# A change to a kernel

A Trainium2 kernel in raw Bass for eight cores. Each change is traced through the code before it is run; then its result is given, and at the end why.

## The inputs

From the reference program:

~~~python
D_MODEL = 1024
BATCH = 8
SEQ = 2048
DEPTH = 1
DEC_BATCH = 128
DEC_SEQ = 8
PAST_LEN = 2048
PAGE_SIZE = 128
HEAD_DIM = 64
H_FOX = 8
H_DIFF = 4
V_DIFF = 2 * HEAD_DIM
W_FOX = H_FOX * HEAD_DIM
W_DIFF_QK = H_DIFF * 2 * HEAD_DIM
W_DIFF_V = H_DIFF * V_DIFF
D_FF = -(-8 * D_MODEL // (3 * 256)) * 256
Q_BLOCK = 128
ALPHA = (2 * DEPTH) ** 0.25
BETA = (8 * DEPTH) ** -0.25
LN_EPS = 1e-5
NEG_INF = -1e30
FORGET_BIAS_INIT = 3.0
COL_SPLITS = (W_FOX, W_FOX, W_FOX, H_FOX, W_DIFF_QK, W_DIFF_QK, W_DIFF_V, D_MODEL, D_MODEL)
D_IN = sum(COL_SPLITS)
def setup_inputs(seed: int = 0) -> dict:
    key = jax.random.key(seed)
    ks = jax.random.split(key, 40)
    n_pages = PAST_LEN // PAGE_SIZE
    n_used = DEC_BATCH * n_pages
    n_phys = (5 * n_used) // 4
    def nrm(k, shape, scale=1.0):
        return jax.random.normal(k, shape, jnp.float32) * scale
    page_table = jax.random.permutation(ks[0], n_phys)[:n_used].reshape(DEC_BATCH, n_pages).astype(jnp.int32)
    return {
        "x_prompt": nrm(ks[1], (BATCH, SEQ, D_MODEL)),
        "x_sample": nrm(ks[2], (DEC_BATCH, DEC_SEQ, D_MODEL)),
        "c_prompt": nrm(ks[3], (BATCH, D_MODEL)),
        "c_sample": nrm(ks[4], (DEC_BATCH, D_MODEL)),
        "cache_k_fox": nrm(ks[5], (DEPTH, n_phys, PAGE_SIZE, H_FOX, HEAD_DIM)),
        "cache_v_fox": nrm(ks[6], (DEPTH, n_phys, PAGE_SIZE, H_FOX, HEAD_DIM)),
        "cache_logf_fox": jax.nn.log_sigmoid(FORGET_BIAS_INIT + nrm(ks[7], (DEPTH, n_phys, PAGE_SIZE, H_FOX))),
        "cache_k_diff": nrm(ks[8], (DEPTH, n_phys, PAGE_SIZE, H_DIFF, 2, HEAD_DIM)),
        "cache_v_diff": nrm(ks[9], (DEPTH, n_phys, PAGE_SIZE, H_DIFF, V_DIFF)),
        "page_table": page_table,
        "w_ada": nrm(ks[10], (DEPTH, D_MODEL, 6 * D_MODEL), 0.5 * D_MODEL ** -0.5),
        "b_ada": nrm(ks[11], (DEPTH, 6 * D_MODEL), 0.01),
        "w_in": nrm(ks[12], (DEPTH, D_MODEL, D_IN), D_MODEL ** -0.5),
        "b_forget": FORGET_BIAS_INIT + nrm(ks[13], (DEPTH, H_FOX), 0.1),
        "lambda_q1": nrm(ks[14], (DEPTH, HEAD_DIM), 0.1),
        "lambda_k1": nrm(ks[15], (DEPTH, HEAD_DIM), 0.1),
        "lambda_q2": nrm(ks[16], (DEPTH, HEAD_DIM), 0.1),
        "lambda_k2": nrm(ks[17], (DEPTH, HEAD_DIM), 0.1),
        "subln_gain": 1.0 + nrm(ks[18], (DEPTH, V_DIFF), 0.02),
        "w_branch_a": nrm(ks[19], (DEPTH, W_FOX, D_MODEL), BETA * W_FOX ** -0.5),
        "w_branch_b": nrm(ks[20], (DEPTH, W_DIFF_V, D_MODEL), BETA * W_DIFF_V ** -0.5),
        "w_out": nrm(ks[21], (DEPTH, D_MODEL, D_MODEL), BETA * D_MODEL ** -0.5),
        "ln1_gain": 1.0 + nrm(ks[22], (DEPTH, D_MODEL), 0.02),
        "ln1_bias": nrm(ks[23], (DEPTH, D_MODEL), 0.02),
        "w_ffn_gate": nrm(ks[24], (DEPTH, D_MODEL, D_FF), BETA * D_MODEL ** -0.5),
        "w_ffn_up": nrm(ks[25], (DEPTH, D_MODEL, D_FF), BETA * D_MODEL ** -0.5),
        "w_ffn_down": nrm(ks[26], (DEPTH, D_FF, D_MODEL), BETA * D_FF ** -0.5),
        "ln2_gain": 1.0 + nrm(ks[27], (DEPTH, D_MODEL), 0.02),
        "ln2_bias": nrm(ks[28], (DEPTH, D_MODEL), 0.02),
    }
~~~

## The kernel

This version passes the check below. Parts that the changes do not touch are left out, as marked.

~~~python
from contextlib import ExitStack
import numpy as np
import concourse.bass as bass
import concourse.mybir as mybir
from concourse.bass_utils import run_bass_kernel_spmd
F32 = mybir.dt.float32
BF16 = mybir.dt.bfloat16
I32 = mybir.dt.int32
AF = mybir.ActivationFunctionType
ALU = mybir.AluOpType
AX = mybir.AxisListType
NCORES = 8
D = 1024
KC = 8
T = 2048
DFF = 2816
FC = 22
DIN = 5128
NR = 17
# ... lines 20 to 24 left out
SH1, SC1 = 0, 8
G1, SH2, SC2, G2 = 0, 1024, 2048, 3072
NW, NP = 5, 7
LAG = 3
NPT = 4
# ... lines 30 to 48 stand in the diff
        t += dt
        done += w * dt
# ... lines 51 to 54 left out
    for ph, i, dt, w in LENGTHS:
        e = share[(ph, i)]
        while n < 128 and e >= t0 + (t1 - t0) * n / 127:
            at.setdefault((ph, i), []).append(ITEMS[n])
# ... lines 59 to 65 stand in the diff
        self.sem = nc.alloc_semaphore(name)
        self.n = 0
        self.at = {}
        self.last = None
    def up(self, *event, by=1):
        self.n += by
        self.at[event] = self.n
        self.last = event
        return self.sem, by
    def alias(self, *event):
        self.at[event] = self.n
# ... lines 77 to 86 left out
    def wait_ge(self, count, *event):
        value = count.at[event]
        if value > self.passed.get(count, 0):
            self.passed[count] = value
            self.eng.wait_ge(count.sem, value)
# ... lines 92 to 107 left out
        self.scalar_tensor_tensor, self.reciprocal, self.reduce_sum = eng.scalar_tensor_tensor, eng.reciprocal, eng.reduce_sum
# ... lines 109 to 113 left out
def build_program(n_phys):
# ... lines 115 to 130 left out
    w_fg = din("w_fg", [D, DFF]); w_fu = din("w_fu", [D, DFF]); w_fd = din("w_fd", [DFF, D])
# ... lines 132 to 137 left out
    mod = nc.dram_tensor("mod", [NR, 4 * D], F32, kind="Internal").ap()
    zkeep = nc.dram_tensor("zkeep", [T, D], F32, kind="Internal").ap()
# ... lines 140 to 164 stand in the diff
            te = e + 1e-3 * (k + 1)
# ... lines 166 to 172 left out
    ORDER = []
    for n, (use, free, x) in enumerate(WUSE):
        ORDER.append((max(use - WLEAD, WUSE[n - NW][1] if n >= NW else -1e6), 0, x))
    for n, (use, x) in enumerate(PUSE):
        ORDER.append((max(use - PLEAD, ss_at[(n - NP) // 4] if n >= NP else -1e6), 1, ("keys", n)))
# ... lines 178 to 190 stand in the diff
    pslot = lambda n: n % NP
    STAGE = {}
    for ph in (P1F, P1D):
        for nm, b in ph:
# ... lines 195 to 202 left out
            if nm[0] == "V":
                for t in [] if s else range(16):
                    STAGE[(base, t)] = len(STAGE)
                if s or ph is P1F:
# ... lines 207 to 213 stand in the diff
    es = ExitStack()
    with es:
# ... lines 216 to 221 left out
        modT = sb("modT", [128, 16, NR]); badaT = sb("badaT", [128, 16])
# ... lines 223 to 234 left out
        r3 = sb("r3", [128, 8 * 2176], BF16)
        r4 = sb("r4", [128, 8192], BF16)
        rp = sb("rp", [128, NP * 2048 + 2048 + 4096 + 2048 + 1024 + 2048], BF16)
        rv = sb("rv", [128, 3072], BF16)
        oS = sb("oS", [128, 1024])
        wr = [sb(f"wr{i}", [128, 2048], BF16) for i in range(NW)]
        psall = es.enter_context(nc.psum_tensor("ps", [128, 4096], F32))
        psum = [psall[:, i * 512:(i + 1) * 512] for i in range(8)]
        r1f, r3f, r4f = (r[:, :].bitcast(F32) for r in (r1, r3, r4))
        QT = r1[:, 0:16384].rearrange("p (k t) -> p k t", t=T)
        oTs = r1[:, 16384:17408].rearrange("p (k t) -> p k t", t=128)
# ... lines 246 to 257 left out
        KT = r2[:, 0:8192].rearrange("p (k t) -> p k t", t=T)
# ... lines 259 to 261 left out
        def aT(f):
            if f < 8:
                return r2[:, f * 2048:(f + 1) * 2048]
            if f < 11:
# ... lines 266 to 279 stand in the diff
        stage = [r4f[:, 2048 + i * 512:2560 + i * 512] for i in range(4)]
        xsn = r4f[:, 2048:3072].rearrange("p (k t) -> p k t", t=128); xst = r4f[:, 3072:4096].rearrange("p (k t) -> p k t", t=128)
        PT = [r4[:, i * 1024:(i + 1) * 1024].rearrange("p (x q) -> p x q", q=512) for i in range(NPT)]
# ... lines 283 to 289 left out
        sg = [r4f[:, 3072 + i * 512:3584 + i * 512] for i in range(2)]
# ... lines 291 to 294 left out
        QBD = rp[:, o:o + 2048].rearrange("p (k s c) -> p k s c", s=16, c=16); o += 2048
        biasAll = rp[:, o:o + 4096].bitcast(F32).rearrange("p (h b g) -> p h b g", b=16, g=16); o += 4096
        PTnew = rp[:, o:o + 2048].rearrange("p (b c) -> p b c", c=128); mTs = rp[:, o:o + 1024].rearrange("p (k t) -> p k t", t=128); o += 2048
        PTs = [rp[:, o + i * 512:o + i * 512 + 512].rearrange("p (j c) -> p j c", c=128) for i in range(2)]; o += 1024
        tmpS = [rp[:, o + i * 1024:o + (i + 1) * 1024].bitcast(F32) for i in range(2)]
        oAs = rp[:, o:o + 1024]; sqs = rp[:, o + 1024:o + 2048].bitcast(F32)
        gts = rp[:, 0:4096].bitcast(F32).rearrange("p (f t) -> p f t", t=128)
        abs_ = [rp[:, 4096 + i * 2048:6144 + i * 2048].rearrange("p (k n) -> p k n", n=256) for i in range(4)]
# ... lines 303 to 308 stand in the diff
        osel = rv[0:16, 1024:2048].bitcast(F32); Vs = rv[:, 2048:3072]
        aTs = rv[:, 0:FC * 128].rearrange("p (f t) -> p f t", t=128)
        zs = oS[:, :]
        accS, pgsum = ident_f, tri_f
        filled = Count(nc, "psum_filled")
        by_act = Count(nc, "written_by_act"); by_dve = Count(nc, "written_by_dve"); by_pool = Count(nc, "written_by_pool")
# ... lines 315 to 320 stand in the diff
        st_out = [Count(nc, f"stage_stored{i}") for i in range(4)]; lf_out = Count(nc, "logf_stored")
        ba_got = [Count(nc, f"bada_in_slot{i}") for i in range(2)]; mod_out = [Count(nc, f"mod_stored{i}") for i in range(2)]
        o_got = Count(nc, "sample_o_moved"); g_out = [Count(nc, f"gate_stored{i}") for i in range(4)]; g_back = Count(nc, "gates_back")
        xt_got = [Count(nc, f"x_in_slot{i}") for i in range(4)]; z_out = [Count(nc, f"z_stored{i}") for i in range(4)]
# ... lines 325 to 331 stand in the diff
        def ps(*key):
            return psum[bank.get(key, 3)]
        def even(i):
            return i % 2 == 0
        RINGS = {"g": (0, 2, 3, 4, 5, 6, 7), "s": (4, 5, 6, 7), "o": (0, 2, 3)}
        def pe_program(pe):
            held, turn, ring_now = {}, {"g": 0, "s": 0, "o": 0}, ["g"]
            def fill(ring, freed, *key):
                b = RINGS[ring][turn[ring] % len(RINGS[ring])]
                turn[ring] += 1
                if b in held:
                    pe.wait_ge(held[b][0], *held[b][1])
                held[b] = (freed, key)
                bank[key] = b
                return psum[b]
# ... lines 347 to 357 left out
            def w512(*x):
                return weights(*x)[:, :].rearrange("p (k n) -> p k n", n=512)
            def accumulate(out, pairs):
                for i, (l, r) in enumerate(pairs):
                    ins = pe.matmul(out, lhsT=l, rhs=r, start=(i == 0), stop=(i == len(pairs) - 1))
                return ins
            def done(*x):
                filled.alias("done", *x)
# ... lines 366 to 403 left out
            def tail(n):
# ... lines 405 to 410 left out
                if 2 <= n < 6:
# ... lines 412 to 415 left out
                    for q in range(2):
                        for br in range(2):
                            c0 = (2 * q + br) * 128
                            ins = accumulate(p_[:, c0:c0 + 128], [(w[:, 4 * br + k, q * 128:(q + 1) * 128], oTs[:, 4 * br + k, :]) for k in range(4)])
                    ins.then_inc(*filled.up("br", S, n - 2))
# ... lines 421 to 427 stand in the diff
                    back(S)
            def items(ph, i):
                for n in AT.get((ph, i), ()):
                    if n < 128 and even(n):
                        score(n // 2)
                    elif n < 128:
                        values(n // 2)
                    elif n == 128:
                        select(15)
# ... lines 437 to 451 stand in the diff
                if nm[0] != "V":
                    w = w256(nm, b)
# ... lines 454 to 468 stand in the diff
                    for t in (list(range(16)) if prompt else []) + ([S] if sample else []):
# ... lines 470 to 512 left out
            def attend(X):
                nm = "AB"[X]
                V = Vf if X == 0 else Vd
# ... lines 516 to 525 left out
                for i in range(len(PAIRS) + LAG):
# ... lines 527 to 561 left out
                    ins.then_inc(*filled.up("v", X, i))
                    if kb == last:
# ... lines 564 to 571 stand in the diff
                ring_now[0] = "g"
            def rows(b):
                w = w256("ada", b)
                p_ = single(by_dve, "rows", b)
                accumulate(p_[0:NR, 0:256], [(cT[:, k, :], w[:, k, :]) for k in range(KC)]).then_inc(*filled.up("rows", b))
                done("ada", b)
# ... lines 578 to 607 left out
            def outproj(t):
                for h in range(2):
# ... lines 610 to 614 left out
                    if t == 15:
                        done("WO", 2 * h)
# ... lines 617 to 641 stand in the diff
# ... lines 642 to 659 left out
        def act_program(act):
# ... lines 661 to 669 left out
            def items(ph, i):
                for n in AT.get((ph, i), ()):
                    u = n // 2
                    if n < 128 and even(n):
                        act.wait_ge(by_dve, "sadd", u)
                        if u >= 2:
                            act.wait_ge(filled, "pv", u - 2)
                            act.wait_ge(by_dve, "psum", u - 2)
                        act.activation(out=PTs[u % 2], in_=tmpS[u % 2].rearrange("p (j c) -> p j c", c=128), func=AF.Exp).then_inc(*by_act.up("sexp", u))
                    elif (n < 128 and u % 4 == 0 and u) or n == 128:
                        b = u // 4 - 1
                        act.wait_ge(filled, "sel", b)
                        if b:
                            act.wait_ge(o_got, b - 1)
                        act.copy(out=osel, in_=ps("sel", b)[0:16, :]).then_inc(*by_act.up("sel", b))
                    elif n == 130:
                        act.wait_ge(filled, "oTs")
                        act.copy(out=oTs, in_=ps("oTs")[:, :].bitcast(BF16).rearrange("p (k t) -> p k t", t=128)).then_inc(*by_act.up("oTs"))
                    elif n == 136:
                        normal(S, zs)
                    elif n == 137:
                        features(S)
# ... lines 692 to 701 left out
            def features(t):
                act.wait_ge(filled, "h2T", t)
                out = oTs if t == S else QT[:, :, t * 128:(t + 1) * 128]
                act.copy(out=out, in_=ps("h2T", t)[:, :].bitcast(BF16).rearrange("p (k t) -> p k t", t=128)).then_inc(*by_act.up("h2T", t))
# ... lines 706 to 711 stand in the diff
# ... lines 712 to 743 left out
                                     in_=ps("bias", hf, q)[:, :].rearrange("p (q b g) -> p q b g", b=8, g=16)).then_inc(*by_act.up("bias", hf, q))
# ... lines 745 to 748 left out
            def attend(X):
                for i in range(len(PAIRS) + LAG):
                    if i < len(PAIRS):
# ... lines 752 to 760 left out
                        else:
                            b = bank.get(("e", X, i, 0), 4)
                            act.activation(out=PT[i % NPT][:, :, j0 * 128:512],
                                           in_=psall[:, b * 512:(b + 2) * 512].rearrange("p (x q) -> p x q", q=512)[:, :, 0:(4 - j0) * 128], func=AF.Exp,
                                           bias=biasD[:, c, kb, p:p + 1], scale=1.0).then_inc(*by_act.up("e", X, i, 1))
                            by_act.alias("e", X, i, 0)
# ... lines 767 to 776 stand in the diff
# ... lines 777 to 788 left out
            def branch(i):
                p, c = i // 4, i % 4
                for f in (2 * p, 2 * p + 1):
# ... lines 792 to 797 left out
                    if c == 3:
                        for br in range(2):
# ... lines 800 to 803 left out
# ... lines 804 to 825 stand in the diff
                items("1f", i)
# ... lines 827 to 846 left out
        def dve_program(dve):
            def own():
                dve.wait_ge(by_dve, *by_dve.last)
            v3 = lambda ap: ap.rearrange("p (s q) -> p s q", q=8)
            hq = lambda ap: ap.rearrange("p j (h q) -> p j h q", q=8)
            def items(ph, i):
                for n in AT.get((ph, i), ()):
                    u = n // 2
                    b, pg = u // 4, u % 4
# ... lines 856 to 861 stand in the diff
                            dve.wait_ge(by_act, "bias", 1, 1)
                        if u >= 2:
                            dve.wait_ge(by_act, "sexp", u - 2)
                        dve.tensor_tensor(out=hq(tv[:, :, 0:64]), in0=hq(sv[:, :, 0:64]),
                                          in1=biasAll[:, :, b, pg * 4:pg * 4 + 4].rearrange("p h g -> p g h").unsqueeze(3).to_broadcast([128, 4, 8, 8]), op=ALU.add)
                        dve.tensor_tensor(out=hq(tv[:, :, 64:128]), in0=hq(sv[:, :, 64:128]),
# ... lines 868 to 891 stand in the diff
                dve.reciprocal(out=small[:, 40:41], in_=ps("rl", b)[:, 0:1]).then_inc(*by_dve.up("rl", b))
# ... lines 893 to 982 left out
            def affine(t, z, tmp, out, G, B_):
# ... lines 984 to 993 stand in the diff
# ... lines 994 to 1090 left out
            def attend(X):
# ... lines 1092 to 1143 left out
                for i in range(len(PAIRS) + LAG):
# ... lines 1145 to 1156 left out
                    if kb == 4 * c + 3:
                        dve.wait_ge(filled, "o", X, c, p)
                        own()
                        if X == 0:
                            finish_fox(c, p)
                            if p == 3:
                                by_dve.alias("oAB", X, c)
# ... lines 1164 to 1171 stand in the diff
# ... lines 1172 to 1181 left out
            def rows(b):
                dve.wait_ge(filled, "rows", b)
                dve.wait_ge(ba_got[b % 2], b)
                if b >= 10:
                    dve.wait_ge(mod_out[b % 2], b - 2)
                dve.tensor_tensor(out=mrow[b % 2], in0=ps("rows", b)[0:NR, 0:256], in1=badab[b % 2], op=ALU.add).then_inc(*by_dve.up("rows", b))
            def branch(i):
                p, c = i // 4, i % 4
                for f in (2 * p, 2 * p + 1):
# ... lines 1191 to 1199 left out
                    dve.tensor_tensor(out=mT[:, f, c * 512:(c + 1) * 512], in0=gtmp[0], in1=gtmp[1], op=ALU.add).then_inc(*by_dve.up("m", f, c))
            def gate_up(f):
# ... lines 1202 to 1215 stand in the diff
                dve.wait_ge(zt_got[n % 4], t)
# ... lines 1217 to 1228 left out
            def down():
# ... lines 1230 to 1232 left out
                for t in ZTILES:
                    if t == S:
                        dve.wait_ge(bcf_got, "g2s")
# ... lines 1236 to 1241 stand in the diff
            dve.wait_ge(by_pool, "tri")
# ... lines 1243 to 1257 left out
            dve.wait_ge(by_act, "lam_exp")
# ... lines 1259 to 1271 stand in the diff
            dve.tensor_tensor(out=four(xst), in0=four(xsn), in1=row(SC1), op=ALU.mult).then_inc(*by_dve.up("hTs0"))
# ... lines 1273 to 1326 left out
        def pool_program(pool):
# ... lines 1328 to 1356 left out
            def rows(w, r0, nr, c0, ncols):
                return w[r0:r0 + nr, c0:c0 + ncols].rearrange("(k p) n -> p k n", p=128)
            def gather(out, table, index):
                return pool.indirect_dma_start(out=out, out_offset=None, in_=table, in_offset=bass.IndirectOffsetOnAxis(ap=index, axis=0))
            for x in ORDER:
# ... lines 1362 to 1374 left out
                if x[0] == "ABs":
                    if x[1] == 0:
                        pool.wait_ge(filled, "pv", 63)
# ... lines 1378 to 1383 stand in the diff
                        pool.wait_ge(filled, "h2T", S)
                    pool.dma_start(out=wd[:, f:f + 2, :], in_=rows(w_fd, f * 128, 256, 0, D)).then_inc(*wd_got.up("all", by=16))
# ... lines 1386 to 1416 left out
        def sp_program(sp):
# ... lines 1418 to 1421 left out
            def items(ph, i):
                for n in AT.get((ph, i), ()):
                    u = n // 2
                    if (n < 128 and n % 2 and u % 4 == 0 and u) or n == 128:
                        b = u // 4 - 1
                        sp.wait_ge(by_act, "sel", b)
                        sp.dma_start(out=oS[8 * b:8 * b + 8, 0:512], in_=osel[0:8, :]).then_inc(*o_got.up(b, 0, by=16))
                        sp.dma_start(out=oS[8 * b:8 * b + 8, 512:1024], in_=osel[8:16, :]).then_inc(*o_got.up(b, by=16))
                    if n == 129:
                        sp.wait_ge(filled, "pv", 63)
                        for x in range(12, 16):
                            sp.wait_ge(g_out[x % 4], x)
                        sp.dma_start(out=gts, in_=gkeep.rearrange("f p t -> p f t")).then_inc(*g_back.up("all", by=16))
                    if n == 134:
                        sp.wait_ge(filled, "br", S, 3)
                        for dst, src in ((sc2s, by_token(SC2)), (Gs, every_row(ln1g)), (Bs, every_row(ln1b)), (g1s, by_token(G1)), (sh2s, by_token(SH2))):
                            sp.dma_start(out=dst, in_=src).then_inc(*bcs_got.up("sc2", by=16))
                    if n == 130:
                        sp.wait_ge(by_dve, "oAs")
                        sp.dma_start(out=zs, in_=xs_in).then_inc(*xs2_got.up("xs", by=16))
# ... lines 1442 to 1449 left out
            sp.dma_start(out=badaT[:, :], in_=b_adaT).then_inc(*consts.up("all", by=16))
            for c in range(4):
# ... lines 1452 to 1458 stand in the diff
                        sp.wait_ge(by_act if even(k) else by_dve, "hT", (i - NX) // 8, k)
# ... lines 1460 to 1491 left out
            for i, (c, p, kb) in enumerate(PAIRS):
                if kb == 4 * c + 3:
                    b = 8 + 4 * c + p
                    if b < 23:
# ... lines 1496 to 1507 stand in the diff
                    for f in (i // 4 * 2, i // 4 * 2 + 1):
# ... lines 1509 to 1527 left out
            for t in range(16):
                sp.wait_ge(by_act, "zn", t)
                sp.dma_start(out=zkeep[t * 128:(t + 1) * 128, :], in_=xt[t % 4]).then_inc(*z_out[t % 4].up(t, by=16))
# ... lines 1531 to 1536 stand in the diff
            sp.dma_start(out=g2b, in_=every_row(mod[0:1, G2:G2 + D])).then_inc(*bcf_got.up("g2", by=16))
            def load_z(n):
                t = ZTILES[n]
                if n >= 4:
# ... lines 1541 to 1547 stand in the diff
# ... lines 1548 to 1615 left out
    return tuple(np.ascontiguousarray(o.astype(np.float32)) for o in outs)
~~~

## The check

Each version is built for the chip and then run in the instruction-level simulator with its race detector on. The run must end, and the outputs must be finite and agree with the reference within bounds. A version can fail by a data race, a semaphore race, a deadlock, NaN or inf, wrong values, a read of memory that it has not written, or a refusal by the build. The simulator fills memory that was never written with NaN and refuses most reads of bytes that still belong to an earlier tile.

## Change 1, to the kernel above

~~~diff
--- before.py
+++ after.py
@@ -30,19 +30,20 @@
 NX = 16
 S = "S"
 PAIRS = [(c, p, kb) for c in range(4) for p in range(4) for kb in range(4 * c + 4)]
-STEP = {i: n for n, i in enumerate(i for i, (c, p, kb) in enumerate(PAIRS) if kb % 4 == 2)}
+STEP = ({i: n for n, i in enumerate(i for i, (c, p, kb) in enumerate(PAIRS) if kb % 4 == 2)},
+        {i: n for n, i in enumerate(i for i, (c, p, kb) in enumerate(PAIRS) if kb == 4 * c + 3)})
 P1F = [("QA", 0), ("QA", 1), ("QBs", 0), ("QBs", 1), ("KBs", 0), ("KBs", 1), ("VBs", 0), ("KA", 0), ("KA", 1), ("VA", 0)]
 P1D = [("QB", 0), ("QB", 1), ("KB", 0), ("KB", 1), ("VB", 0)]
 LENGTHS = ([("1f", i, {"Q": 16, "K": 16, "V": 20}[n[0]] if n[-1] != "s" else 2, 0.6) for i, (n, _) in enumerate(P1F)]
-           + [("2f", i, 5.5, 0.8) for i in range(40)]
+           + [("2f", i, 5.5, 0.65) for i in range(40)]
            + [("1d", i, 15, 0.6) for i in range(5)]
-           + [("2d", i, 5, 1.0) for i in range(40)]
+           + [("2d", i, 5 * (i // 4 + 1), 1.0) for i in range(16)]
            + [("3", i, 14, 0.9) for i in range(16)]
            + [("4", i, 10, 0.5) for i in range(16)]
-           + [("F", i, 16, 0) for i in range(22)])
-FIRST_ITEM, LAST_ITEM = ("1f", 7), ("4", 5)
+           + [("F", i, 4, 0.75) for i in range(88)])
+FIRST_ITEM, LAST_ITEM = ("1f", 7), ("F", 39)
 ITEMS = [0] + [n for u in range(1, 64) for n in (2 * u, 2 * u - 1)] + [127]
-LATE = {6: [128], 7: [129], 8: [130], 9: [131, 132], 10: [133, 134], 12: [135, 136], 14: [137]}
+LATE = {40: [128], 42: [129], 44: [130], 45: [131, 132], 46: [133, 134], 50: [135, 136], 53: [137]}
 def make_plan():
     t, done, at, ends, share = 0.0, 0.0, {}, {}, {}
     for ph, i, dt, w in LENGTHS:
@@ -59,7 +60,7 @@
             n += 1
     assert n == 128
     for i in LATE:
-        at[("4", i)] = LATE[i]
+        at[("F", i)] = LATE[i]
     return at, ends
 class Count:
     def __init__(self, nc, name):
@@ -140,25 +141,26 @@
     gkeep = nc.dram_tensor("gkeep", [16, 128, 128], F32, kind="Internal").ap()
     AT, ENDS = make_plan()
     WLEAD, PLEAD = 50.0, 26.0
+    ADA = (4, 0, 5, 1, 6, 2, 7, 3)
     TURN = (3, 5)
     def blocks_of(ph, i):
         if ph == "1f" or ph == "1d":
             nm, b = (P1F if ph == "1f" else P1D)[i]
             return [(nm, 0), (nm, 1)] if nm[0] == "V" else [(nm, b)]
         if ph == "2f":
-            return [("ada", 8 + 4 * c + p) for n, (c, p, kb) in enumerate(PAIRS) if STEP.get(n) == i and kb == 4 * c + 2]
+            return [("ada", 8 + 4 * c + p) for n, (c, p, kb) in enumerate(PAIRS) if STEP[0].get(n) == i and kb == 4 * c + 2]
         if ph == "3":
             return [("GA", i // 4), ("GB", i // 4), ("AB", i // 4)] if i % 4 == 0 else []
         if ph == "4":
             return [("WO", n) for n in range(4)] if i == 0 else []
         if ph == "F":
-            return [("FG", i // 2), ("FU", i // 2)] if i % 2 == 0 else []
+            return [("FG", i // 8), ("FU", i // 8)] if i % 8 == 0 else []
         return []
-    WUSE = [(-100.0 + n, -99.0 + n, ("ada", b)) for n, b in enumerate((4, 5, 6, 7, 0, 1, 2, 3))]
+    WUSE = [(-100.0 + n, -99.0 + n, ("ada", b)) for n, b in enumerate(ADA)]
     PUSE, pv_at, ss_at = [], {}, {}
     for ph, i, dt, _ in LENGTHS:
         e = ENDS[(ph, i)]
-        held = dt * (4 if ph == "3" else 16 if ph == "4" else 2 if ph == "F" else 1)
+        held = dt * (4 if ph == "3" else 16 if ph == "4" else 8 if ph == "F" else 1)
         if ph != "2f":
             WUSE += [(e - dt, e - dt + held, x) for x in blocks_of(ph, i)]
         for k, n in enumerate(AT.get((ph, i), ())):
@@ -178,13 +180,15 @@
         ORDER.append((max(pv_at[n // 4] - PLEAD, pv_at[(n - NP) // 4] if n >= NP else -1e6), 1, ("vals", n)))
     for x in range(4):
         ORDER.append((pv_at[63] + 1, 2, ("ABs", x)))
+        ORDER.append((pv_at[63] + 2, 2, ("WOs", x)))
     for x in range(11):
-        ORDER.append((ENDS[("F", x + 2)], 2, ("WD", x)))
+        ORDER.append((ENDS[("F", 56 + 2 * x)], 2, ("WD", x)))
+        ORDER.append((ENDS[("F", 87)] + 1 + x, 2, ("late", x)))
     ORDER.sort(key=lambda o: o[0])
     ORDER = [o[2] for o in ORDER]
     WPLACE = {}
     for x in ORDER:
-        if x[0] not in ("keys", "vals", "ABs", "WD"):
+        if x[0] not in ("keys", "vals", "ABs", "WOs", "WD", "late"):
             WPLACE[x] = len(WPLACE)
     WLIST = list(WPLACE)
     wslot = lambda *x: WPLACE[x] % NW
@@ -207,7 +211,7 @@
                     STAGE[(base, S)] = len(STAGE)
     STAGED = list(STAGE)
     GATED = [(f, c) for p in range(4) for c in range(4) for f in (2 * p, 2 * p + 1)]
-    SWILIST = [(f, c) for f in range(FC) for c in (0, 1, 2, 3, S)]
+    SWILIST = [(f, c) for f in range(FC) for c in range(4)]
     SWIGLU = {x: n for n, x in enumerate(SWILIST)}
     ZTILES = list(range(16)) + [S]
     ZTURN = {t: n for n, t in enumerate(ZTILES)}
@@ -266,14 +270,14 @@
                 return r4[:, (f - 8) * 2048:(f - 7) * 2048]
             if f < 19:
                 return r3[:, (f - 11) * 2048:(f - 10) * 2048]
-            late = [wslot("FG", 10), wslot("FU", 10)]
             gone = [wslot("FG", 9), wslot("FU", 9)]
-            spare = [i for i in range(NW) if i not in late + gone]
+            spare = [i for i in range(NW) if i not in lslot + gone]
             return wr[(spare + gone)[f - 19]][:, :]
         hT = r3[:, 0:16384].rearrange("p (k t) -> p k t", t=T)
         hTs = r3[:, 16384:17408].rearrange("p (k t) -> p k t", t=128)
         xt = [r3f[:, i * 1024:(i + 1) * 1024] for i in range(4)]
         g1b, Gb, Bb, sc2b = (r3f[:, 4096 + i * 1024:5120 + i * 1024] for i in range(4))
+        lslot = [wslot("FG", 10), wslot("FU", 10)]
         Agb, Abb, g2n, b2n = (r1f[:, i * 1024:(i + 1) * 1024] for i in range(4))
         zt = [r1f[:, 4096 + i * 1024:5120 + i * 1024] for i in range(4)]
         xin = [r2[:, :].bitcast(F32)[:, i * 512:(i + 1) * 512] for i in range(NX)]
@@ -303,6 +307,8 @@
         g1s, Gs, Bs, sc2s, sh2s = (rp[:, 4096 + i * 2048:6144 + i * 2048].bitcast(F32) for i in range(5))
         h2bs = rp[:, 14336:15360]; ltmps = [rp[:, 16384 + i * 1024:17408 + i * 1024].bitcast(F32) for i in range(2)]
         htmps = rp[:, 18432:20480].bitcast(F32)
+        wos = [r3[:, 8192 + i * 2048:10240 + i * 2048].rearrange("p (k n) -> p k n", n=512) for i in range(4)]
+        sgl = [rp[:, 24576 + i * 512:25088 + i * 512].bitcast(F32).rearrange("p (f t) -> p f t", t=128) for i in range(2)]
         wd = rp[:, 0:FC * 1024].rearrange("p (f d) -> p f d", d=1024)
         g2b = rp[:, FC * 1024:FC * 1024 + 2048].bitcast(F32)
         om = rv[:, 0:1024].bitcast(F32); KsT = rv[:, 0:1024].rearrange("p (k t) -> p k t", t=128)
@@ -315,6 +321,7 @@
         w_got = [Count(nc, f"weights_in_slot{i}") for i in range(NW)]
         k_got = [Count(nc, f"keys_in_slot{i}") for i in range(NP)]; v_got = [Count(nc, f"values_in_slot{i}") for i in range(NP)]
         wd_got = Count(nc, "down_weights_landed"); ab_got = Count(nc, "sample_branch_weights_landed")
+        wos_got = Count(nc, "sample_out_weights_landed"); late_got = Count(nc, "sample_ffn_weights_landed")
         consts = Count(nc, "constants_landed"); conds = Count(nc, "conditions_landed"); ptabs = Count(nc, "page_table_landed")
         wfa_got = Count(nc, "wfa_landed"); lg_got = Count(nc, "past_logf_landed")
         x_got = [Count(nc, f"xT_in_slot{i}") for i in range(NX)]; xs_got = Count(nc, "xsT_landed")
@@ -325,7 +332,7 @@
         bc_got = Count(nc, "rows_landed"); bc2_got = Count(nc, "rows_landed_late"); bcs_got = Count(nc, "sample_rows_landed")
         bcf_got = Count(nc, "ffn_rows_landed"); zt_got = [Count(nc, f"z_in_slot{i}") for i in range(4)]
         y_out = [Count(nc, f"y_stored{i}") for i in range(4)]; ys_out = Count(nc, "ys_stored"); xs2_got = Count(nc, "xs_landed")
-        every = [filled, by_act, by_dve, by_pool, *w_got, *k_got, *v_got, wd_got, ab_got, consts, conds, ptabs, wfa_got, lg_got, *x_got, xs_got, *st_out,
+        every = [filled, by_act, by_dve, by_pool, *w_got, *k_got, *v_got, wd_got, ab_got, wos_got, late_got, consts, conds, ptabs, wfa_got, lg_got, *x_got, xs_got, *st_out,
                  lf_out, *ba_got, *mod_out, o_got, *g_out, g_back, *xt_got, *z_out, bc_got, bc2_got, bcs_got, bcf_got, *zt_got, *y_out,
                  ys_out, xs2_got]
         bank = {}
@@ -421,7 +428,8 @@
                 if n in (6, 7):
                     h = n - 6
                     pe.wait_ge(by_dve, "mTs", 3)
-                    ws = [w512("WO", 2 * h + i) for i in range(2)]
+                    pe.wait_ge(wos_got, "all")
+                    ws = wos[2 * h:2 * h + 2]
                     p_ = fill("g", by_dve, "out", S, h)
                     accumulate(p_[:, :], [(mTs[:, k, :], ws[k // 4][:, k % 4, :]) for k in range(8)]).then_inc(*filled.up("out", S, h))
                 if n == 8:
@@ -437,15 +445,15 @@
                     else:
                         tail(n - 129)
             pe.wait_ge(by_dve, "cT")
-            p_ = fill("g", by_dve, "modT")
-            for b in (4, 5, 6, 7, 0, 1, 2, 3):
+            for b in ADA:
                 w = w256("ada", b)
+                if b >= 4:
+                    p_ = fill("g", by_dve, "modT", b % 4)
                 for q in range(2):
-                    i = (SC1 if b >= 4 else SH1) + 2 * (b % 4) + q
+                    i = 2 * (b < 4) + q
                     ins = accumulate(p_[:, i * NR:(i + 1) * NR], [(w[:, k, q * 128:(q + 1) * 128], cT[:, k, :]) for k in range(KC)])
                 ins.then_inc(*filled.up("ada", b))
                 done("ada", b)
-            filled.alias("modT")
             def project(ph, i):
                 nm, b = (P1F if ph == "1f" else P1D)[i]
                 base, sample, prompt = nm[0:2], ph == "1f", nm[-1] != "s"
@@ -454,15 +462,15 @@
                     for c in (list(range(4)) if prompt else []) + ([S] if sample else []):
                         if c == S:
                             pe.wait_ge(by_dve, "hTs")
-                        else:
-                            pe.wait_ge(by_act, "hT", c, 6)
-                            pe.wait_ge(by_dve, "hT", c, 7)
                         h, n = (hTs, 128) if c == S else (hT[:, :, c * 512:(c + 1) * 512], 512)
                         for f in (2 * b, 2 * b + 1):
                             who = by_dve if (c == S and nm[0] == "Q") or (nm[0] == "Q" and not even(f)) else by_act
                             p_ = fill("g", who, base, f, c)
-                            accumulate(p_[:, 0:n], [(w[:, k, (f % 2) * 128:(f % 2 + 1) * 128], h[:, k, :]) for k in range(KC)]).then_inc(
-                                *filled.up(base, f, c))
+                            for k in range(KC):
+                                if c != S:
+                                    pe.wait_ge(by_act if even(k) else by_dve, "hT", c, k)
+                                ins = pe.matmul(p_[:, 0:n], lhsT=w[:, k, (f % 2) * 128:(f % 2 + 1) * 128], rhs=h[:, k, :], start=k == 0, stop=k == KC - 1)
+                            ins.then_inc(*filled.up(base, f, c))
                     done(nm, b)
                 else:
                     ws = [w512(nm, x) for x in range(2)]
@@ -564,8 +572,8 @@
                         filled.alias("o", X, c, p)
                         if X == 0:
                             rows(8 + c * 4 + p)
-                    if i in STEP:
-                        items("2f" if X == 0 else "2d", STEP[i])
+                    if i in STEP[X]:
+                        items("2f" if X == 0 else "2d", STEP[X][i])
                     if c and p == 0 and kb == TURN[X]:
                         turned(c - 1)
                 turned(3)
@@ -617,25 +625,39 @@
                         done("WO", 2 * h + 1)
             def gate_up(f):
                 ws, q = (w256("FG", f // 2), w256("FU", f // 2)), slice((f % 2) * 128, (f % 2 + 1) * 128)
-                for c in (0, 1, 2, 3, S):
-                    h, n = (oTs, 128) if c == S else (QT[:, :, c * 512:(c + 1) * 512], 512)
+                for c in range(4):
                     if f == 0:
-                        pe.wait_ge(by_act, "h2T", S if c == S else 4 * c + 3)
+                        pe.wait_ge(by_act, "h2T", 4 * c + 3)
                     for x in range(2):
                         p_ = fill("g", (by_act, by_dve)[x], "gu", f, c, x)
-                        accumulate(p_[:, 0:n], [(ws[x][:, k, q], h[:, k, :]) for k in range(KC)]).then_inc(*filled.up("gu", f, c, x))
-                if f % 2:
-                    done("FG", f // 2)
-                    done("FU", f // 2)
+                        accumulate(p_[:, :], [(ws[x][:, k, q], QT[:, k, c * 512:(c + 1) * 512]) for k in range(KC)]).then_inc(*filled.up("gu", f, c, x))
+                    if f % 2 and c == 3:
+                        done("FG", f // 2)
+                        done("FU", f // 2)
+                    items("F", 4 * f + c)
+            def late_gate_up(x):
+                pe.wait_ge(late_got, x)
+                pe.wait_ge(by_act, "h2T", S)
+                p_ = fill("g", by_dve, "late", x)
+                for i in range(2):
+                    for g in range(2):
+                        w = wr[lslot[g]][:, :].rearrange("p (k n) -> p k n", n=256)
+                        ins = accumulate(p_[:, (2 * i + g) * 128:(2 * i + g + 1) * 128], [(w[:, k, i * 128:(i + 1) * 128], oTs[:, k, :]) for k in range(KC)])
+                ins.then_inc(*filled.up("late", x))
             def down():
                 for t in ZTILES:
                     for h in range(2):
                         if h == 0:
                             pe.wait_ge(wd_got, "all")
-                            pe.wait_ge(by_dve, "a", FC - 1, S if t == S else t // 4)
+                            if t == S:
+                                pe.wait_ge(by_dve, "late", 10)
+                            else:
+                                pe.wait_ge(by_dve, "a", FC - 1, t // 4)
                         p_ = fill("g", by_dve, "down", t, h)
                         accumulate(p_[:, :], [((aTs[:, f, :] if t == S else aT(f)[:, t * 128:(t + 1) * 128]), wd[:, f, h * 512:(h + 1) * 512])
                                               for f in range(FC)]).then_inc(*filled.up("down", t, h))
+                    if t != S and t < 11:
+                        late_gate_up(t)
             for i in range(len(P1F)):
                 project("1f", i)
                 items("1f", i)
@@ -706,6 +728,7 @@
             def h_by_features(c):
                 for k in range(0, KC, 2):
                     i = c * 8 + k
+                    act.wait_ge(by_dve, "modT", k // 2)
                     act.wait_ge(x_got[i % NX], c, k)
                     act.activation(out=hT[:, k, c * 512:(c + 1) * 512], in_=xin[i % NX], func=AF.Identity, bias=modT[:, SH1 + k, 0:1],
                                    scale=modT[:, SC1 + k, 0:1]).then_inc(*by_act.up("hT", c, k))
@@ -767,10 +790,10 @@
                     if i < LAG:
                         continue
                     c, p, kb = PAIRS[i - LAG]
-                    if i - LAG in STEP:
-                        items("2f" if X == 0 else "2d", STEP[i - LAG])
                     if X and kb == 3 and i > LAG + 3:
                         inverse_rms(*PAIRS[i - LAG - 4][0:2])
+                    if i - LAG in STEP[X]:
+                        items("2f" if X == 0 else "2d", STEP[X][i - LAG])
                     if c and p == 0 and kb == TURN[X]:
                         turned(X, c - 1)
                 if X:
@@ -804,22 +827,27 @@
                             act.activation(out=gst[n % 4], in_=ps("gate", f, S, br)[:, 0:128], func=AF.Tanh, scale=0.5).then_inc(
                                 *by_act.up("gate", f, S, br))
             def gate_up(f):
-                for c in (0, 1, 2, 3, S):
+                for c in range(4):
                     u = SWIGLU[(f, c)]
-                    n = 128 if c == S else 512
                     act.wait_ge(filled, "gu", f, c, 0)
                     if u >= 2:
                         act.wait_ge(by_dve, "a", *SWILIST[u - 2])
                     if u == 0:
                         for x in range(12, 16):
                             act.wait_ge(g_out[x % 4], x)
-                    act.activation(out=sg[u % 2][:, 0:n], in_=ps("gu", f, c, 0)[:, 0:n], func=AF.Silu).then_inc(*by_act.up("gu", f, c, 0))
+                    act.activation(out=sg[u % 2], in_=ps("gu", f, c, 0)[:, :], func=AF.Silu).then_inc(*by_act.up("gu", f, c, 0))
+                    items("F", 4 * f + c)
             def down():
                 for t in ZTILES:
+                    if t != S and t < 11:
+                        act.wait_ge(filled, "late", t)
+                        if t >= 2:
+                            act.wait_ge(by_dve, "late", t - 2)
+                        act.activation(out=sgl[t % 2], in_=ps("late", t)[:, :].rearrange("p (f x t) -> p f x t", x=2, t=128)[:, :, 0, :], func=AF.Silu).then_inc(
+                            *by_act.up("late", t))
                     deviation(20 + 4 * (ZTURN[t] % 2), "ln2", t)
             act.wait_ge(by_dve, "lam_sum")
             act.activation(out=small[:, 2:4], in_=small[:, 0:2], func=AF.Exp).then_inc(*by_act.up("lam_exp"))
-            act.wait_ge(by_dve, "modT")
             h_by_features(0)
             for i in range(len(P1F)):
                 project("1f", i)
@@ -856,6 +884,8 @@
                     if n < 128 and even(n):
                         tv = tmpS[u % 2].rearrange("p (j c) -> p j c", c=128)
                         sv = ps("sadd", u)[:, :].rearrange("p (j c) -> p j c", c=128)
+                        if u:
+                            add_up(u - 1)
                         dve.wait_ge(filled, "ss", u)
                         if u == 0:
                             own()
@@ -868,24 +898,31 @@
                                           in1=alibS[:, pg * 4:pg * 4 + 4, :].unsqueeze(3).to_broadcast([128, 4, 8, 8]), op=ALU.add).then_inc(
                             *by_dve.up("sadd", u))
                     elif n < 128:
-                        by_key = PTs[u % 2].rearrange("p j c -> p c j")
-                        dve.wait_ge(by_act, "sexp", u)
-                        if pg == 0:
-                            if b:
-                                dve.wait_ge(filled, "acc", b - 1)
-                            dve.reduce_sum(out=accS[:, :], in_=by_key, axis=AX.X).then_inc(*by_dve.up("psum", u))
-                        else:
-                            own()
-                            dve.reduce_sum(out=pgsum[:, :], in_=by_key, axis=AX.X).then_inc(*by_dve.up("pgsum", u))
-                            own()
-                            dve.tensor_tensor(out=accS[:, :], in0=accS[:, :], in1=pgsum[:, :], op=ALU.add).then_inc(*by_dve.up("psum", u))
+                        if u == 63:
+                            add_up(u)
                         if pg == 3:
-                            dve.wait_ge(by_dve, "PTnew", 7)
-                            own()
-                            dve.tensor_tensor(out=accS[:, :], in0=accS[:, :], in1=PTnew[:, b, :], op=ALU.add).then_inc(*by_dve.up("psum", u))
                             normalize(b)
                     elif n >= 129:
                         tail(n - 129)
+            def add_up(u):
+                b, pg, by_key = u // 4, u % 4, PTs[u % 2].rearrange("p j c -> p c j")
+                dve.wait_ge(by_act, "sexp", u)
+                if pg == 0:
+                    if b:
+                        dve.wait_ge(filled, "acc", b - 1)
+                    else:
+                        own()
+                        dve.wait_ge(by_act, "bias", 1, 1)
+                    dve.reduce_sum(out=accS[:, :], in_=by_key, axis=AX.X).then_inc(*by_dve.up("psum", u))
+                else:
+                    own()
+                    dve.reduce_sum(out=pgsum[:, :], in_=by_key, axis=AX.X).then_inc(*by_dve.up("pgsum", u))
+                    own()
+                    dve.tensor_tensor(out=accS[:, :], in0=accS[:, :], in1=pgsum[:, :], op=ALU.add).then_inc(*by_dve.up("psum", u))
+                if pg == 3:
+                    dve.wait_ge(by_dve, "PTnew", 7)
+                    own()
+                    dve.tensor_tensor(out=accS[:, :], in0=accS[:, :], in1=PTnew[:, b, :], op=ALU.add).then_inc(*by_dve.up("psum", u))
             def normalize(b):
                 dve.wait_ge(filled, "acc", b)
                 own()
@@ -984,10 +1021,12 @@
                 scaled(16 if t == S else 4 * (t % 2), z, tmp, out, G, B_, "h2G", "h2", "ln1", t)
             def h_by_features(c):
                 for k in range(1, KC, 2):
-                    i = c * 8 + k
-                    dve.wait_ge(x_got[i % NX], c, k)
-                    dve.tensor_scalar(out=hT[:, k, c * 512:(c + 1) * 512], in0=xin[i % NX], scalar1=modT[:, SC1 + k, 0:1], scalar2=modT[:, SH1 + k, 0:1],
-                                      op0=ALU.mult, op1=ALU.add).then_inc(*by_dve.up("hT", c, k))
+                    h_tile(c, k)
+            def h_tile(c, k):
+                i = c * 8 + k
+                dve.wait_ge(x_got[i % NX], c, k)
+                dve.tensor_scalar(out=hT[:, k, c * 512:(c + 1) * 512], in0=xin[i % NX], scalar1=modT[:, SC1 + k, 0:1], scalar2=modT[:, SH1 + k, 0:1],
+                                  op0=ALU.mult, op1=ALU.add).then_inc(*by_dve.up("hT", c, k))
             def project(ph, i):
                 nm, b = (P1F if ph == "1f" else P1D)[i]
                 base, sample, prompt = nm[0:2], ph == "1f", nm[-1] != "s"
@@ -1164,8 +1203,8 @@
                             rows(8 + c * 4 + p)
                         else:
                             finish_diff(c, p)
-                    if i - LAG in STEP:
-                        items("2f" if X == 0 else "2d", STEP[i - LAG])
+                    if i - LAG in STEP[X]:
+                        items("2f" if X == 0 else "2d", STEP[X][i - LAG])
                     if X and kb == 2 and i > LAG + 2:
                         squares(*PAIRS[i - LAG - 3][0:2])
                     if c and p == 0 and kb == TURN[X]:
@@ -1202,14 +1241,17 @@
                 if f == 11:
                     for t in range(12, 16):
                         dve.wait_ge(z_out[t % 4], t)
-                for c in (0, 1, 2, 3, S):
+                for c in range(4):
                     u = SWIGLU[(f, c)]
-                    n = 128 if c == S else 512
-                    out = aTs[:, f, :] if c == S else aT(f)[:, c * 512:(c + 1) * 512]
                     dve.wait_ge(filled, "gu", f, c, 1)
                     dve.wait_ge(by_act, "gu", f, c, 0)
-                    dve.tensor_tensor(out=out, in0=ps("gu", f, c, 1)[:, 0:n], in1=sg[u % 2][:, 0:n], op=ALU.mult).then_inc(*by_dve.up("a", f, c))
+                    dve.tensor_tensor(out=aT(f)[:, c * 512:(c + 1) * 512], in0=ps("gu", f, c, 1)[:, :], in1=sg[u % 2], op=ALU.mult).then_inc(*by_dve.up("a", f, c))
                     by_dve.alias("gu", f, c, 1)
+                    items("F", 4 * f + c)
+            def late_gate_up(x):
+                dve.wait_ge(by_act, "late", x)
+                dve.tensor_tensor(out=aTs[:, 2 * x:2 * x + 2, :], in0=ps("late", x)[:, :].rearrange("p (f x t) -> p f x t", x=2, t=128)[:, :, 1, :],
+                                  in1=sgl[x % 2], op=ALU.mult).then_inc(*by_dve.up("late", x))
             def sum2(t):
                 n = ZTURN[t]
                 z = zt[n % 4]
@@ -1236,6 +1278,8 @@
                     sum2(t)
                     z = zt[ZTURN[t] % 4]
                     scaled(20 + 4 * (ZTURN[t] % 2), z, z, z, g2n, b2n, "zg", "y", "ln2", t)
+                    if t != S and t < 11:
+                        late_gate_up(t)
             dve.memset(QBD[:, :, :, :], 0.0).then_inc(*by_dve.up("zeros"))
             dve.wait_ge(conds, "c")
             dve.tensor_copy(out=cT[:, :, :], in_=ccf).then_inc(*by_dve.up("cT"))
@@ -1259,13 +1303,16 @@
             dve.tensor_tensor(out=small[:, 4:5], in0=small[:, 3:4], in1=small[:, 2:3], op=ALU.subtract).then_inc(*by_dve.up("lam_diff"))
             own()
             dve.tensor_scalar_add(out=lamc[:, 0:1], in0=small[:, 4:5], scalar1=-LAMBDA_INIT).then_inc(*by_dve.up("lamc"))
-            dve.wait_ge(filled, "modT")
-            dve.tensor_tensor(out=modT[:, :, :], in0=ps("modT")[:, 0:16 * NR].rearrange("p (i r) -> p i r", r=NR),
-                              in1=badaT[:, :].unsqueeze(2).to_broadcast([128, 16, NR]), op=ALU.add).then_inc(*by_dve.up("mod_sum"))
-            own()
-            dve.tensor_scalar_add(out=modT[:, 8:16, :], in0=modT[:, 8:16, :], scalar1=1.0).then_inc(*by_dve.up("modT"))
-            own()
-            h_by_features(0)
+            for q in range(4):
+                dve.wait_ge(filled, "ada", q)
+                sc, sh = slice(SC1 + 2 * q, SC1 + 2 * q + 2), slice(SH1 + 2 * q, SH1 + 2 * q + 2)
+                p_ = ps("modT", q)[:, 0:4 * NR].rearrange("p (i r) -> p i r", r=NR)
+                dve.scalar_tensor_tensor(out=modT[:, sc, :], in0=p_[:, 0:2, :], scalar=1.0, in1=badaT[:, sc].unsqueeze(2).to_broadcast([128, 2, NR]), op0=ALU.add,
+                                         op1=ALU.add)
+                dve.tensor_tensor(out=modT[:, sh, :], in0=p_[:, 2:4, :], in1=badaT[:, sh].unsqueeze(2).to_broadcast([128, 2, NR]), op=ALU.add).then_inc(
+                    *by_dve.up("modT", q))
+                own()
+                h_tile(0, 2 * q + 1)
             dve.wait_ge(xs_got, "xsT")
             four = lambda ap: ap.rearrange("p k (b q) -> p k b q", q=8)
             row = lambda i: modT[:, i:i + 8, 1:NR].unsqueeze(3).to_broadcast([128, 8, 16, 8])
@@ -1378,6 +1425,20 @@
                     for br, w in ((0, w_ba), (1, w_bb)):
                         pool.dma_start(out=abs_[x[1]][:, 4 * br:4 * br + 4, :], in_=rows(w, 0, 512, x[1] * 256, 256)).then_inc(*ab_got.up("all", by=16))
                     continue
+                if x[0] == "WOs":
+                    if x[1] == 0:
+                        pool.wait_ge(by_dve, "h2", 15)
+                    pool.dma_start(out=wos[x[1]], in_=rows(w_out, (x[1] % 2) * 512, 512, (x[1] // 2) * 512, 512)).then_inc(*wos_got.up("all", by=16))
+                    continue
+                if x[0] == "late":
+                    if x[1] == 0:
+                        pool.wait_ge(filled, "done", "FU", 10)
+                    else:
+                        pool.wait_ge(filled, "late", x[1] - 1)
+                    for g, w in ((0, w_fg), (1, w_fu)):
+                        pool.dma_start(out=wr[lslot[g]][:, :].rearrange("p (k n) -> p k n", n=256), in_=rows(w, 0, D, x[1] * 256, 256)).then_inc(
+                            *late_got.up(x[1], by=16))
+                    continue
                 if x[0] == "WD":
                     f = 2 * x[1]
                     if f == 0:
@@ -1452,7 +1513,7 @@
                 for k in range(KC):
                     i = c * 8 + k
                     if i == 4:
-                        sp.wait_ge(filled, "ada", 0)
+                        sp.wait_ge(filled, "ada", 5)
                     if i == 8:
                         sp.wait_ge(filled, "ada", 2)
                     if i >= NX:
@@ -1496,12 +1557,12 @@
                         load_bias(b + 1)
                     sp.wait_ge(by_dve, "rows", b)
                     sp.dma_start(out=mod[:, (b - 8) * 256:(b - 7) * 256], in_=mrow[b % 2]).then_inc(*mod_out[b % 2].up(b, by=16))
-                if i in STEP:
-                    items("2f", STEP[i])
+                if i in STEP[0]:
+                    items("2f", STEP[0][i])
             for i in range(len(P1D)):
                 project("1d", i)
                 items("1d", i)
-            for i in range(40):
+            for i in range(16):
                 items("2d", i)
             for i in range(16):
                 if i % 4 == 3:
@@ -1531,6 +1592,8 @@
                 if t + 3 < 16:
                     load_x(t + 3)
                 items("4", t)
+            for n in range(88):
+                items("F", n)
             sp.wait_ge(by_dve, "h2", S)
             sp.wait_ge(by_act, "zn", S)
             sp.wait_ge(filled, "h2T", S)
@@ -1541,7 +1604,7 @@
                     sp.wait_ge(y_out[n % 4], ZTILES[n - 4])
                 src = zs if t == S else zkeep[t * 128:(t + 1) * 128, :]
                 sp.dma_start(out=zt[n % 4], in_=src).then_inc(*zt_got[n % 4].up(t, by=16))
-            sp.wait_ge(filled, "gu", FC - 1, S, 1)
+            sp.wait_ge(filled, "gu", FC - 1, 3, 1)
             load_z(0)
             for dst, src in ((Agb, ln1g), (Abb, ln1b), (g2n, ln2g), (b2n, ln2b)):
                 sp.dma_start(out=dst, in_=every_row(src)).then_inc(*bcf_got.up("all", by=16))
~~~

### Trace

1. Hunks, in order.
- Constants: `STEP` becomes a pair of dicts; the "2d" phase has 16 steps and "F" has 88; items end at ("F", 39); the tail 128..137 sits at F40..F53.
- Plan: `ADA` order, `FG`/`FU` blocks every 8 F steps, Pool entries "WOs" and "late", `WD` later.
- Lists and views: `SWILIST` without S; new `lslot`, `wos` (r3), `sgl` (rp); semaphores `wos_got`, `late_got`.
- PE: four modT banks, a wait per k on hT, `wos` in the tail, items in `gate_up`, `late_gate_up`.
- ACT: wait on modT per pair, items after `inverse_rms`, Silu for late.
- DVE: `add_up` moved to the next score, modT in four parts, late product.
- Pool: two new loads. SP: x gates, F items, wait on `gu` (21,3,1).

2. modT. `fill("g", by_dve, "modT", b % 4)` runs for b = 4, 5, 6, 7, so there are four different ring banks; b = 0..3 reuse the open `p_`. For q = 0: b = 4 writes columns 0..33 and b = 0 writes 34..67. DVE waits `filled, "ada", q`, the later of the two, and reads `p_[:, 0:2]` as scale and `p_[:, 2:4]` as shift. The next PE write goes to another bank, so there is no collision. The four accumulations in one bank follow one another and each finishes first, so a start clears no open group. `scalar_tensor_tensor` has one PSUM input and one SBUF input, which is legal; (p + 1) + bada equals the old sum. Each release key ("modT", q) exists on `by_dve`.

3. Does ACT or DVE read modT too early? ACT has k = 0, 2, 4, 6 and waits modT 0, 1, 2, 3; columns SC1+k and SH1+k are the first of pair q. DVE runs `own()` and then `h_tile(0, 2 * q + 1)`, the second of the pair. The scale instruction has no increment of its own, but the shift instruction follows it on the strict FIFO of VectorE. The same shape serves `sadd`. For xst all of modT is needed, and the last `own()` covers q = 3. Closed.

4. SP gates: i = 4 waits `ada` 5, the third fill, and i = 8 waits `ada` 2, the sixth. PE's ada matmuls need only cT and weights. DVE needs x tile 5 only after modT 2. No cycle.

5. PE per-k waits. Even k waits `by_act`, odd k `by_dve`, in all four chunks, before the matmul that reads that k. The group stays open in its own bank while PE waits; the first has start, the eighth stop, and `then_inc` is on the last. Later projections follow these in PE order.

6. Item order is 0, 2, 1, 4, 3 .. 126, 125, 127. DVE: score 0; score 1 runs `add_up(0)` and then sadd 1; values 0; score 2 runs `add_up(1)`. Middle, u = 4: `add_up(3)` sets psum 3; values 3 normalizes batch 0 after `acc` 0; score 5 runs `add_up(4)`, which waits `acc` 0. Last: score 63 sums 62, then values 63 sums 63 and normalizes 15. ACT's sexp u waits psum u-2, done at score u-1. `add_up(u - 1)` waits sexp u-1, issued one item earlier. No cycle, and every u is summed once.

7. Is accS, an alias of `ident_f`, overwritten too early, now that the first sum is an item sooner? The new branch runs `own()` and waits `by_act, "bias", 1, 1`. The other readers of `ident_f` and `tri_f` are among lines left out. This stays a residual risk and not a finding.

8. "2d" steps. `STEP[1]` has 16 entries at kb = 4c+3, matching 16 plan steps with dt 5, 10, 15, 20, and SP walks 16. DVE runs `finish_diff(c, p)` and then items. For c = 0 the step is kb = 3, where ACT also has `inverse_rms`; it now precedes the items, so ACT does not sit in an item wait while DVE could need that result. PE issues the pair's last value matmul before its items, so DVE's wait on "o" is met. Several items at once keep the same sequence on each engine. Closed.

9. Pool order. `pv_at[63]` is about the end of F39, so ABs falls near F40.25 and WOs near F40.5. FG5 is at F27.5, FG6 at F35.5, FU6 at the start of F40 (slot of FG4, freed there), FG7 at F43.5. Thus f = 10 to 13 have their weights ahead of the ABs wait on `pv` 63, which PE reaches at F39. WD0 at the end of F56 waits `h2T` S, issued at F53; FU8 at the start of F56 is before it. FG10 and FU10 are at F67.5 and F72, and late comes after F87. No cycle shows.

10. `wos` covers r3 columns 8192..16383, the bytes of `g1b, Gb, Bb, sc2b` and of aT(15..18). The load waits `h2` 15, the end of the affine reads. PE waits all 64 counts of `wos_got`; `ws[k // 4][:, k % 4, :]` is rows 128k and columns 512h, as loaded. The read is at F50, and aT(15) is written from F60 after `gu` (15,0,1), a later `filled` value. Closed.

11. F tail. `done` for FG and FU comes at f odd, c = 3, with `filled` already at `gu` (f,3,1). PE emits gu, ACT Silu, DVE product, then items on each, so an item wait never precedes the work it needs. aTs (rv columns 0..2815) overlaps osel and Vs, but its first write is now the late product, after the whole tail.

12. Late weights. Slots of FG10 and FU10 reload after `done` FU 10. aT(19..21) uses the other three: FU8's slot at f = 19, FG9's at 20 and FU9's at 21, each finished earlier. For x, both DMAs bring `late_got` to 32(x+1); load x waits `late` x-1, so loads on this semaphore do not overlap between blocks. The bank holds gate0, up0, gate1, up1 of 128 columns each; ACT takes index 0, DVE index 1, and DVE waits ACT, so the bank is never read by both at once. Shapes are [128, 2, 128] throughout.

13. `sgl` is rp 24576..25599; rp ends at 14336+2048+4096+2048+1024+2048 = 25600. g2b ends at 24576. The old `sqs`/`tmpS[1]` users precede h2T S. ACT waits late t-2 before reuse. In `down`, PE issues down t and then late t; ACT does late t and then deviation t; DVE does sum2 t, scaled, late t. PE at S waits late 10, so all 22 features are written. SP overwrites QT in r1 after `gu` (21,3,1), while late reads oTs at 16384..17407, beyond zt's end at 16384.

14. No printed fault remains. The riskiest new access is the `wos` load into r3, closed by `pool.wait_ge(by_dve, "h2", 15)` before it and by the later `gu` wait after it. The unseen readers of the constants under accS and the readers of changed event names in omitted lines keep some doubt. The forecast is a pass.

Verdict before the run: it passes the check (chance of passing: 79 in 100).

### Result

The version passed the check.

## Why change 1 passed

A near version failed with a data race:

~~~text
PsumBankConflict: PSUM bank conflict (core 0): PE WRITE(ps) and the earlier DVE READ(ps) both use PSUM bank 0, partitions 0-31, and nothing orders them: the earlier instruction is DVE instruction #15 and engine PE is only synchronized with DVE instructions through #2.
Prior Instruction I-14862 : DVE TensorTensor out=[dt.float32@modT_set:[[272, 128], [1, 34]]] in=[dt.float32@ps_set:[[4096, 128], [1, 34]], dt.float32@badaT_set:[[16, 128], [1, 2], [0, 17]]] op=AluOpType.add  update:S[written_by_dve]++1
[cut]
~~~

From that version to this one (the hunks that bear on the fault; one other is left out):

~~~diff
--- before.py
+++ after.py
@@ -446,13 +446,13 @@
                         tail(n - 129)
             pe.wait_ge(by_dve, "cT")
-            p_ = fill("g", by_dve, "modT")
             for b in ADA:
                 w = w256("ada", b)
+                if b >= 4:
+                    p_ = fill("g", by_dve, "modT", b % 4)
                 for q in range(2):
-                    i = (SC1 if b >= 4 else SH1) + 2 * (b % 4) + q
+                    i = 2 * (b < 4) + q
                     ins = accumulate(p_[:, i * NR:(i + 1) * NR], [(w[:, k, q * 128:(q + 1) * 128], cT[:, k, :]) for k in range(KC)])
                 ins.then_inc(*filled.up("ada", b))
                 done("ada", b)
-            filled.alias("modT")
             def project(ph, i):
                 nm, b = (P1F if ph == "1f" else P1D)[i]
@@ -1307,12 +1307,11 @@
                 dve.wait_ge(filled, "ada", q)
                 sc, sh = slice(SC1 + 2 * q, SC1 + 2 * q + 2), slice(SH1 + 2 * q, SH1 + 2 * q + 2)
-                p_ = ps("modT")[:, 0:16 * NR].rearrange("p (i r) -> p i r", r=NR)
-                dve.scalar_tensor_tensor(out=modT[:, sc, :], in0=p_[:, sc, :], scalar=1.0, in1=badaT[:, sc].unsqueeze(2).to_broadcast([128, 2, NR]), op0=ALU.add,
+                p_ = ps("modT", q)[:, 0:4 * NR].rearrange("p (i r) -> p i r", r=NR)
+                dve.scalar_tensor_tensor(out=modT[:, sc, :], in0=p_[:, 0:2, :], scalar=1.0, in1=badaT[:, sc].unsqueeze(2).to_broadcast([128, 2, NR]), op0=ALU.add,
                                          op1=ALU.add)
-                dve.tensor_tensor(out=modT[:, sh, :], in0=p_[:, sh, :], in1=badaT[:, sh].unsqueeze(2).to_broadcast([128, 2, NR]), op=ALU.add).then_inc(
+                dve.tensor_tensor(out=modT[:, sh, :], in0=p_[:, 2:4, :], in1=badaT[:, sh].unsqueeze(2).to_broadcast([128, 2, NR]), op=ALU.add).then_inc(
                     *by_dve.up("modT", q))
                 own()
                 h_tile(0, 2 * q + 1)
-            by_dve.alias("modT")
             dve.wait_ge(xs_got, "xsT")
             four = lambda ap: ap.rearrange("p k (b q) -> p k b q", q=8)
~~~

The place most likely to break is the modT set-up, where PE still writes modT sums while DVE already reads the first ones. Here `p_ = fill("g", by_dve, "modT", b % 4)` opens a new bank for each pair. The "g" ring has seven different banks, so b = 4, 5, 6, 7 get four. Block b and block b + 4 share one, and DVE reads it only after `dve.wait_ge(filled, "ada", q)`, the later of the two writes. PE does not write that bank again in this loop.

The near version shows what this prevents. It had one `fill("g", by_dve, "modT")` before the loop, so all eight blocks wrote one bank while DVE already read quarter by quarter. The message names that pair: a PE write and a DVE TensorTensor read of 34 columns, a shift add, both in bank 0, partitions 0-31, with PE synchronized only through DVE instruction #2. The PSUM page of the Trainium skill states the rule: two engines on one bank and quadrant collide even at disjoint columns, and software must order them. By that page the near version could raise an error on a chip too, when the two accesses overlap in time; it was not run there.

One other hunk of the near diff is not printed; the message concerns only the PSUM bank.

The trace in hindsight. The forecast was right. Step 2 decided it: "there are four different ring banks", with DVE waiting for the later block of each pair.
Step 6 miscounts in "issued one item earlier": from u = 2 on, values u-2 stands between score u-1 and score u, so sexp u-1 is issued two items earlier; the order it argues from still holds. The slot claims of step 9 hold: blocks come every 8 F steps and the two lists alternate over `NW` = 5 slots, so five places before FU6 stands FG4, freed after F39, and five places before FU8 stands FG6, freed after F55.
Step 7 left open the readers of `ident_f` and `tri_f` in left-out lines; the pass settles it for the simulator. Step 9's order rested partly on unprinted plan lines.

To carry over. When a consumer starts on parts of a PSUM result while the producer still writes the rest, check that each part has its own bank (or at least its own quadrant), not only its own columns, as the PSUM page requires.
